# A change to a kernel

A Trainium2 kernel in raw Bass. Each change is traced through the code before it is run; then its result is given, and at the end why.

## The inputs

From the reference program:

~~~python
D_MODEL = 1024
BATCH = 1
SEQ = 256
DEPTH = 2
CHUNK = 64
MEM_LEN = 256
Q_BLOCK = 128
N_MIXERS = 2
DA_HEADS = 6
DA_HEAD_DIM = 64
DA_WIDTH = DA_HEADS * 2 * DA_HEAD_DIM
HG_HEADS = 6
HG_KEY_DIM = 128
HG_VAL_DIM = 128
HG_KEY_WIDTH = HG_HEADS * HG_KEY_DIM
HG_VAL_WIDTH = HG_HEADS * HG_VAL_DIM
MEM_HEADS = 4
MEM_HEAD_DIM = 64
MEM_WIDTH = MEM_HEADS * MEM_HEAD_DIM
MIX_WIDTH = DA_WIDTH + MEM_WIDTH
D_FF_DENSE = 2816
N_EXPERTS = 8
TOP_K = 2
D_FF_EXPERT = 3584
EPS = 1e-6
MASK_VALUE = -1e30
N_A = (DEPTH + 1) // 2
N_B = DEPTH // 2
F32 = jnp.float32
DEPTH_2 = 1
D_MIX = D_MODEL
GLA_HEADS = 4
GLA_DV = (D_MIX // 2) // GLA_HEADS
GLA_DK = GLA_DV // 2
GLA_GATE_RANK = 16
GLA_TAU = 16.0
GLA_CHUNK = 64
MOBA_HEADS = 8
MOBA_HD = (D_MIX - GLA_HEADS * GLA_DV) // MOBA_HEADS
MOBA_BLOCK = 256
MOBA_TOPK = 3
MOBA_QCHUNK = 8
REL_BUCKETS = 32
REL_MAX_DIST = 128
D_FF = 4 * D_MODEL
N_ADA = 6
GLA_QK_W = GLA_HEADS * GLA_DK
GLA_V_W = GLA_HEADS * GLA_DV
D_IN = sum(IN_WIDTHS)
def setup_inputs(seed=0):
    out = dict(first_inputs(seed))
    for name, value in second_inputs(seed + 1).items():
        if name != "x":
            out[name + "_2"] = value
    return out
def setup_inputs(seed=0):
    import zlib
    import numpy as np
    out = dict(_drawn_inputs(seed))
    spreads = {}
    factors = {'a_lam_k1': 3.059,
     'a_lam_q2': 3.217,
     'a_subln': 6.119,
     'a_mem_norm': 8.0,
     'b_norm_mix': 4.196,
     'b_out_norm': 8.0,
     'b_mem_norm': 8.0,
     'dense_norm': 4.298,
     'b_gla_gate_2': 3.188,
     'g_gla_out_2': 3.45,
     'moe_norm': 8.0}
    for name, (base, spread) in spreads.items():
        noise = np.random.default_rng([zlib.crc32(name.encode()), seed]).standard_normal(out[name].shape)
        drawn = base * np.exp(spread * noise) if base else spread * noise
        out[name] = __import__('jax').numpy.asarray(drawn.astype(out[name].dtype))
    for name, factor in factors.items():
        out[name] = (out[name] * factor).astype(out[name].dtype)
    return out
~~~

## The kernel

This version passes the check below. Parts that the changes do not touch are left out, as marked.

~~~python
from contextlib import ExitStack
import numpy as np
import concourse.bass as bass
from concourse import mybir
F32 = mybir.dt.float32
F32R = mybir.dt.float32r
BF16 = mybir.dt.bfloat16
I32 = mybir.dt.int32
U32 = mybir.dt.uint32
ALU = mybir.AluOpType
ACT = mybir.ActivationFunctionType
AX = mybir.AxisListType
P = 128
SEQ = 256
TILES = SEQ // P
D = 1024
# ... lines 17 to 27 left out
EXPERTS = 8
# ... lines 29 to 33 left out
GLA_RANK = 16
# ... lines 35 to 39 left out
N_ADA = 6
ADA_BUFFERS = 3
# ... lines 42 to 45 left out
HID = 256
# ... lines 47 to 59 left out
def constants():
# ... lines 61 to 66 left out
    for level in range(7):
        s, t = a[:, None] >> level, a[None, :] >> level
        c[:, C_TREE + (level + 1) * P:C_TREE + (level + 2) * P] = (t == s + 1) & (s % 2 == 0)
# ... lines 70 to 101 left out
def program(nc, A, consts, buckets, out, semaphores, numbers, known, stages, capacity):
# ... lines 103 to 114 left out
    with ctx:
# ... lines 116 to 134 left out
        sums = sb("sums", [P, 4, 4])
# ... lines 136 to 167 left out
        place = sb("place", [P, 2, TILES, EXPERTS], F32, over)
# ... lines 169 to 181 left out
        bank = [ctx.enter_context(nc.psum_tensor(f"bank{i}", [P, 512], F32)) for i in range(8)]
# ... lines 183 to 193 left out
        for name, blocks in (("kv_a", 1), ("kv_b", 1), ("a_in", 5), ("a_out", 2), ("b_in", 7), ("b_out", 2),
                             ("in_2", 7), ("out_2", 2)):
            B[name] = b
            b += blocks
        class Ring:
            def __init__(self, name, first=0, credit=0):
                self.first, self.credit = first, credit
                self.landed = [semaphore(f"{name}landed{i}") for i in range(RING)]
                self.hi = semaphore(f"{name}hi_ready")
                self.lo = semaphore(f"{name}lo_ready")
# ... lines 204 to 227 left out
        W_dense_up = A["dense_w_gate_up"].rearrange("l (k p) (two n) -> p (l k) two n", p=P, two=2)
        W_dense_down = wide(A["dense_w_down"])
        W_up = A["moe_w_gate_up"].rearrange("l e (k p) (two n) -> p (l e) k two n", p=P, two=2)
# ... lines 231 to 235 left out
        COLS = {"kv_a": columns(512), "kv_b": columns(512), "a_in": columns(3 * DA_W + 256),
                "a_out": columns(D), "b_in": columns(4 * HG_W + 256), "b_out": columns(D),
                "in_2": [(0, 512), (512, 512), (1024, 512), (1552, 512), (2064, 512), (2576, 512)],
                "out_2": columns(D)}
        def repeat(eng, n, body):
            with eng.Fori(0, n) as i:
                body(i)
        def rel_places():
            return work[0:BUCKETS + 1, 0:8], work[0:BUCKETS + 1, 8:520], work[0:8, 520:1032]
        def lam_place():
            return work[:, 1032:1288].rearrange("p (a n) -> p a n", a=4)
        def bias_place(i):
            return kv[:, i % 2].rearrange("p m (t s) -> p m t s", t=TILES)
        def part(buf, start, *dims):
            n = int(np.prod(dims))
            names = "abc"[:len(dims)]
            pattern = "p (" + " ".join(names) + ") -> p " + " ".join(names)
            return buf[:, start:start + n].rearrange(pattern, **dict(zip(names, dims)))
        class Pairs:
            def __init__(self, tag, n, qT, kT, q_cols, k_cols, probs, probsT, v, dv, first):
                self.tag, self.n, self.qT, self.kT = tag, n, qT, kT
                self.q_cols, self.k_cols = q_cols, k_cols
                self.probs, self.probsT, self.v, self.dv, self.first = probs, probsT, v, dv, first
        diff_bias = part(work, 7168, TILES, SEQ)
        diff_sum = part(work, 7680, 4, P)
        head_scratch = part(work, 8192, TILES, HG_W)
        diff = Pairs("diff", DA_HEADS, part(work, 0, DA_HEADS, SEQ), part(work, 1536, DA_HEADS, SEQ),
                     [proj[:, t, i * P:(i + 1) * P] for i in range(DA_HEADS) for t in range(TILES)],
                     [proj[:, t, DA_W + i * P:DA_W + (i + 1) * P] for i in range(DA_HEADS) for t in range(TILES)],
                     [part(work, 3072 + 1024 * k, 2, TILES, SEQ) for k in range(2)],
                     [part(work, 5120 + 1024 * k, 2, TILES, SEQ) for k in range(2)],
                     lambda i, m, t: proj[:, t, 2 * DA_W + i * P:2 * DA_W + (i + 1) * P], P, 0)
        def memory_pairs(tag, layer, q0):
            kvl = kv[:, layer]
            return Pairs(tag, MEM_PAIRS, part(work, 0, MEM_PAIRS, SEQ), part(work, 512, MEM_PAIRS, SEQ),
                         [proj[:, t, q0 + i * P:q0 + (i + 1) * P] for i in range(MEM_PAIRS) for t in range(TILES)],
                         [kvl[:, t, i * P:(i + 1) * P] for i in range(MEM_PAIRS) for t in range(TILES)],
                         [part(work, 3072 + 1024 * k, 2, TILES, SEQ) for k in range(2)],
                         [part(work, 5120 + 1024 * k, 2, TILES, SEQ) for k in range(2)],
                         lambda i, m, t: kvl[:, t, 256 + (2 * i + m) * 64:256 + (2 * i + m + 1) * 64], 64, 768)
        a_mem = memory_pairs("a_mem", 0, 3 * DA_W)
        b_mem = memory_pairs("b_mem", 1, 4 * HG_W)
        M0 = 3 * 512 + GLA_RANK
        moba = Pairs("moba", MOBA_PAIRS, part(work2, 0, MOBA_PAIRS, SEQ), part(work2, 1024, MOBA_PAIRS, SEQ),
                     [proj2[:, t, M0 + i * P:M0 + (i + 1) * P] for i in range(MOBA_PAIRS) for t in range(TILES)],
                     [proj2[:, t, M0 + 512 + i * P:M0 + 512 + (i + 1) * P] for i in range(MOBA_PAIRS) for t in range(TILES)],
                     [proj2[:, k, 0:1024].rearrange("p (m t s) -> p m t s", m=2, t=TILES) for k in range(2)],
                     [proj2[:, k, M0:M0 + 1024].rearrange("p (m t s) -> p m t s", m=2, t=TILES) for k in range(2)],
                     lambda i, m, t: proj2[:, t, M0 + 1024 + (2 * i + m) * 64:M0 + 1024 + (2 * i + m + 1) * 64], 64, 512)
        class Decayed:
            def __init__(self, tag, groups, per, place, keys, v, widths):
                self.tag, self.groups, self.per = tag, groups, per
# ... lines 288 to 296 stand in the diff
                self.widths = widths
                if per == 1:
# ... lines 299 to 304 stand in the diff
        hgrn = Decayed("hgrn", HG_HEADS, 1, work, proj[:, 0, 0:1536],
                       lambda h, t: proj[:, t, 2 * HG_W + h * P:2 * HG_W + (h + 1) * P], None)
        gla = Decayed("gla", GLA_HEADS // 2, 2, work2, proj2[:, 0, 0:512],
                      lambda h, t: proj2[:, t, 512 + h * P:512 + (h + 1) * P], None)
        LEVELS = 7
        def cross_banks(d):
            if d.per == 1:
                return [list(range(h, min(h + 4, d.heads))) for h in range(0, d.heads, 4)]
            return [list(range(hh, d.heads, d.per)) for hh in range(d.per)]
        def out_pieces(d):
            return [(t, h, min(4, d.heads - h)) for t in range(TILES) for h in range(0, d.heads, 4)]
        SCATTER = (1, 3, 6, 7)
        def gla_rankT():
            return work2[0:GLA_RANK, 3584:3840]
        class Loop:
            def __init__(self, name):
                self.gated = semaphore(f"{name}_gated")
                self.hidden = semaphore(f"{name}_hidden")
                self.turned = semaphore(f"{name}_hidden_turned")
                self.hid_hi = semaphore(f"{name}_hidden_hi")
                self.hid_lo = semaphore(f"{name}_hidden_lo")
        class ExpertLoop(Loop):
            def __init__(self, name):
                super().__init__(name)
                self.picked = semaphore(f"{name}_picked")
                self.pick_turned = semaphore(f"{name}_pick_turned")
                self.staged = semaphore(f"{name}_pick_staged")
                self.pickT = semaphore(f"{name}_pickT")
                self.gathered = semaphore(f"{name}_gathered")
                self.slots_hi = semaphore(f"{name}_slots_hi")
                self.slots_lo = semaphore(f"{name}_slots_lo")
                self.y_hi = semaphore(f"{name}_y_hi")
                self.y_lo = semaphore(f"{name}_y_lo")
                self.scattered = semaphore(f"{name}_scattered")
                self.added = semaphore(f"{name}_added")
        dense_loop = Loop("dense")
        expert_loop = ExpertLoop("expert")
        more_loop = ExpertLoop("more")
        ff_loop = Loop("ff")
        def ada_sums(pool):
            acc = part(work, 0, N_ADA, D)
            rows = part(work, N_ADA * D, ADA_BUFFERS, D)
            weights = wide(A["w_ada_2"])
            pool.wait_ge(*at("mix_a"))
            for a in range(N_ADA):
                pool.memset(acc[:, a, :], 0.0).then_inc(ada_ready, 1)
            pool.wait_ge(ada_ready, N_ADA)
            pool.dma_start(work[0:1, 0:N_ADA * D], A["b_ada_2"]).then_inc(ada_bias_in, 16)
            def load_row(k, n):
                pool.dma_start(rows[:, n % ADA_BUFFERS, :], weights[:, k + n // N_ADA, n % N_ADA * D:(n % N_ADA + 1) * D])\
                    .then_inc(ada_in[n % ADA_BUFFERS], 16)
            def row_block(k, last):
                for a in range(N_ADA):
                    ahead = a + ADA_BUFFERS - 1
                    if not last or ahead < N_ADA:
                        pool.wait_ge(ada_ready, N_ADA * k + N_ADA + a)
                        load_row(k, ahead)
                    pool.wait_ge(ada_in[a % ADA_BUFFERS], 32 * k + 16 * (a // ADA_BUFFERS + 1))
                    row = rows[:, a % ADA_BUFFERS, :]
                    pool.tensor_tensor(row, row, c_col[:, k:k + 1].broadcast_to([P, D]), ALU.mult).then_inc(ada_scaled, 1)
                    pool.wait_ge(ada_scaled, N_ADA * k + a + 1)
                    pool.wait_ge(ada_ready, N_ADA * k + a + 1)
                    pool.tensor_tensor(acc[:, a, :], acc[:, a, :], row, ALU.add).then_inc(ada_ready, 1)
            for n in range(ADA_BUFFERS - 1):
                load_row(0, n)
            pool.wait_ge(ada_bias_in, 16)
            pool.wait_ge(*at("ada", "c"))
            for k in range(KC):
                row_block(k, k == KC - 1)
            pool.wait_ge(ada_ready, N_ADA * (KC + 1))
            pool.dma_start(ada_parts, work[:, 0:N_ADA * D]).then_inc(ada_stored, 16)
        def tree_keys(pool, S, tag):
            d = hgrn if tag == "hgrn" else gla
            for level in range(2, LEVELS + 2):
                pool.wait_ge(*at(tag, "before", level))
# ... lines 380 to 387 stand in the diff
        NEXT_ROUND = FIRST_ROUND + RING
        TAIL = FIRST_ROUND + RING * EXPERT_ROUNDS
        NEXT_FIRST = TAIL + RING
        PER_EXPERT = 3 * EXPERT_STEPS // RING
        def expert_order(eng, first, rounds, tail, next_first):
            first()
            with eng.Fori(0, EXPERTS - 1) as e:
                with eng.Fori(0, EXPERT_ROUNDS - 1) as i:
                    rounds(e, i)
                tail(e, False)
                next_first(e)
            with eng.Fori(0, EXPERT_ROUNDS - 1) as i:
                rounds(EXPERTS - 1, i)
            tail(EXPERTS - 1, True)
        @block.sync
        def _(sp):
            def load(R, g, rounds, src, split):
                before = g - R.first - RING + 1 + R.credit
                if before > 0:
                    sp.wait_ge(R.hi, before + RING * rounds)
                    sp.wait_ge(R.lo, before + RING * rounds)
                dst = split(raw[:, g % RING, :])
                for n in range(2):
                    if split is two:
                        d, c = dst[:, :, n, :], src[:, :, n, :]
                    else:
                        k = dst.shape[1] // 2
                        d, c = dst[:, n * k:(n + 1) * k, :], src[:, n * k:(n + 1) * k, :]
                    sp.dma_start(d, c).then_inc(R.landed[g % RING], 16)
            def half(n):
                return lambda u: u[:, 0:4 * n].rearrange("p (k n) -> p k n", k=4)
            def load_block(name, j):
                c, n = COLS[name][j]
                for h in range(2):
                    load(ring, G[name] + 2 * j + h, 0, W[name][:, 4 * h:4 * h + 4, c:c + n], half(n))
            def two(u):
                return u.rearrange("p (k two n) -> p k two n", k=4, two=2)
            def down(u):
                return u.rearrange("p (k n) -> p k n", k=2)
            sp.dma_start(mix[:, :, :], A["mem"][0].rearrange("(t p) d -> p t d", p=P)).then_inc(loaded["mem"], 16)
            sp.dma_start(con[:, 0:P], consts[:, 0:P]).then_inc(loaded["ident"], 16)
            if have("memory"):
                load_block("kv_a", 0)
            sp.dma_start(x[:, :, :], A["x"][0].rearrange("(t p) d -> p t d", p=P)).then_inc(loaded["x"], 16)
            if have("memory"):
                load_block("kv_b", 0)
            for name in ("a_in", "a_out"):
                if have(name):
                    for j in range(len(COLS[name])):
                        load_block(name, j)
            if have("dense"):
                def dense_step(g, rounds, step, n):
                    for s in range(n):
                        for h in range(2):
                            load(ring, g + 2 * s + h, rounds,
                                 W_dense_up[:, 4 * h:4 * h + 4, :, bass.ds((step + s) * HID, HID)], two)
# ... lines 444 to 451 left out
            if have("experts"):
                def experts(R):
                    def up(g, rounds, e, step, h):
                        load(R, g, rounds, W_up[:, bass.ds(e, 1), 4 * h:4 * h + 4, :, bass.ds(step * HID, HID)]
                             .rearrange("p e k two n -> p (e k) two n"), two)
# ... lines 457 to 519 left out
        def _(pool):
# ... lines 521 to 545 left out
            for n, name in enumerate(("a_lam_q1", "a_lam_q2", "a_lam_k1", "a_lam_k2")):
# ... lines 547 to 554 left out
            pool.wait_ge(*at("rel rows"))
# ... lines 556 to 607 left out
        def _(act):
# ... lines 609 to 643 left out
            def product(name, dst, meanwhile=None):
# ... lines 645 to 650 left out
                for j, (c, n) in enumerate(COLS[name]):
# ... lines 652 to 687 left out
            def decayed_out(d):
                act.wait_ge(*at(d.tag, "level", LEVELS + 1))
                done = 0
                for b, heads in enumerate(cross_banks(d)):
                    n = len(heads)
# ... lines 693 to 696 left out
                for n, (t, h0, m) in enumerate(out_pieces(d)):
# ... lines 698 to 729 left out
            def prepare():
# ... lines 731 to 735 left out
                act.activation(rel_places()[2], bank[0][0:8, :], ACT.Copy).then_inc(S("rel rows"), 1)
# ... lines 737 to 777 left out
            if have("hgrn"):
# ... lines 779 to 782 left out
                for n in range(HG_W * TILES // 512):
                    act.wait_ge(*at("hgrn_f", "turned", n))
                    act.activation(flat(hgrn.after)[:, n * 512:(n + 1) * 512], bank[6 + n % 2][:, :], ACT.Sigmoid)
# ... lines 786 to 896 left out
            if have("gla"):
# ... lines 898 to 904 left out
                f = gla.after
# ... lines 906 to 951 left out
        def _(dve):
# ... lines 953 to 964 left out
            def gain_row(n, width=D):
                dve.wait_ge(gain_in[n % 2], 16 * (n // 2 + 1))
                return gain[:, n % 2, 0:width]
# ... lines 968 to 998 left out
            def product(name, added, gate=None):
# ... lines 1000 to 1011 left out
                for j, (c, n) in enumerate(COLS[name]):
# ... lines 1013 to 1018 left out
            def pairs(a, bias=None, scale=PAIR_SCALE):
                def scores(i):
# ... lines 1021 to 1026 left out
                    if bias == "rows":
# ... lines 1028 to 1047 left out
                def outputs(i):
# ... lines 1049 to 1058 left out
                    if a.tag == "diff":
                        dve.tensor_tensor(diff_sum, o.rearrange("p (j d) -> p j d", j=4),
                                          r.unsqueeze(2).broadcast_to([P, 4, a.dv]), ALU.mult).then_inc(S(), 1)
                        dve.wait_ge(*S.last())
                        dve.tensor_tensor(mix[:, :, i * P:(i + 1) * P], diff_sum[:, 0:2, :], diff_sum[:, 2:4, :],
                                          ALU.add).then_inc(S(a.tag, "out", i), 1)
                    else:
                        c = a.first + i * P
                        dve.tensor_tensor(mix[:, :, c:c + P].rearrange("p t (m d) -> p m t d", m=2),
                                          o.rearrange("p (m t d) -> p m t d", m=2, t=TILES),
                                          r.rearrange("p (m t) -> p m t", m=2).unsqueeze(3).broadcast_to([P, 2, TILES, a.dv]),
                                          ALU.mult).then_inc(S(a.tag, "out", i), 1)
                for i in range(a.n):
                    scores(i)
                    if i > 1:
                        outputs(i - 2)
                outputs(a.n - 2)
                outputs(a.n - 1)
            def head_norm(tag, heads, scratch, n, ready, factor=1.0, gate=None):
                w = heads * P
                m = mix[:, :, 0:w]
                m4 = m.rearrange("p t (h d) -> p t h d", h=heads)
                sq = headsq[:, 0:TILES * heads]
                dve.wait_ge(*ready)
                dve.tensor_tensor(scratch, m, m, ALU.mult).then_inc(S(), 1)
                dve.wait_ge(*S.last())
                dve.tensor_reduce(sq, scratch.rearrange("p t (h d) -> p (t h) d", h=heads), AX.X, ALU.add).then_inc(S(), 1)
                dve.wait_ge(*S.last())
                if TILES * heads < TILES * HG_HEADS:
                    dve.memset(headsq[:, TILES * heads:], 1.0)
                dve.tensor_scalar(sq, sq, 1.0 / P, EPS, ALU.mult, ALU.add).then_inc(S(tag, "head variance"), 1)
                dve.wait_ge(*at(tag, "head deviation"))
                dve.reciprocal(sq, sq).then_inc(S(), 1)
                dve.wait_ge(*S.last())
                if factor != 1.0:
                    dve.tensor_scalar(sq, sq, factor, None, ALU.mult).then_inc(S(), 1)
                    dve.wait_ge(*S.last())
                dve.tensor_tensor(m4, m4, sq.rearrange("p (t h) -> p t h", t=TILES).unsqueeze(3).broadcast_to([P, TILES, heads, P]),
                                  ALU.mult).then_inc(S(), 1)
                dve.wait_ge(*S.last())
                if tag == "gla":
                    g = gain_row(n, w)
                    o = dve.tensor_tensor(m, m, g.unsqueeze(1).broadcast_to([P, TILES, w]), ALU.mult)
                else:
                    g = gain_row(n, P)
                    o = dve.tensor_tensor(m4, m4, g.unsqueeze(1).unsqueeze(1).broadcast_to([P, TILES, heads, P]), ALU.mult)
                o.then_inc(S(tag, "head normed"), 1)
                S.also("gain used", n)
                if gate is not None:
                    dve.wait_ge(*S.last())
                    dve.wait_ge(*at(tag, "silu"))
# ... lines 1110 to 1140 stand in the diff
                        if level > 1:
                            dve.wait_ge(*at(tag, "keys", level))
                        dve.tensor_tensor(before[:, :, 0, :], before[:, :, 0, :],
                                          after[:, :, 1, n - 1:n].broadcast_to([P, nb, n]), ALU.mult)\
                           .then_inc(S(tag, "before", level + 1), 1)
                        dve.wait_ge(*S.last())
                        dve.tensor_tensor(after[:, :, 1, :], after[:, :, 1, :],
                                          after[:, :, 0, n - 1:n].broadcast_to([P, nb, n]), ALU.mult).then_inc(S(), 1)
                        dve.wait_ge(*S.last())
                    keep(level - 1)
                    dve.wait_ge(*S.last())
            def mlp_round(R, L, g, rounds, step, nt, n):
                def hidden(p):
                    for t in range(nt):
                        dve.wait_ge(L.gated, nt * (step + p) + t + 1)
                        dve.tensor_tensor(hid[:, p, t, :], gated[:, p, t, :], bank[2 * p + t][:, HID:2 * HID], ALU.mult)\
                           .then_inc(L.hidden, 1)
                def hidden_lo(p):
                    for t in range(nt):
                        dve.wait_ge(L.hid_hi, nt * (step + p) + t + 1)
                        dve.tensor_tensor(hid_lo[:, p, :, t * P:(t + 1) * P],
                                          bank[2 * p + t][:, 0:HID].rearrange("p (k s) -> p k s", k=2),
                                          f32(hid_hi[:, p, :, t * P:(t + 1) * P]), ALU.subtract).then_inc(L.hid_lo, 1)
                split_lo(R, g, rounds)
                split_lo(R, g + 1, rounds)
                split_lo(R, g + 2, rounds)
                hidden(0)
                if n == 2:
                    split_lo(R, g + 3, rounds)
                hidden_lo(0)
                if n == 2:
                    split_lo(R, g + 4, rounds)
                    hidden(1)
                    split_lo(R, g + 5, rounds)
                    hidden_lo(1)
            def add_mlp(label, units, gate=None):
                dve.wait_ge(ring.used, units)
                for t in range(TILES):
                    for n in range(2):
                        c = slice(n * 512, (n + 1) * 512)
                        y = bank[4 + 2 * t + n][:, :]
                        if gate is not None:
                            dve.tensor_tensor(mix[:, t, c], y, gate[:, c], ALU.mult).then_inc(S(), 1)
                            dve.wait_ge(*S.last())
                            y = mix[:, t, c]
                        o = dve.tensor_tensor(x[:, t, c], x[:, t, c], y, ALU.add)
                    o.then_inc(S(label, "added", t), 1)
            if have("memory"):
                S.stage("memory")
                norm("norm_kv_a", mix, proj, 0)
                g = gain_row(1)
# ... lines 1192 to 1250 left out
            if have("hgrn"):
# ... lines 1252 to 1256 left out
                low, high = (lb[:, n, :].unsqueeze(2).broadcast_to([P, HG_HEADS, SEQ]) for n in (2, 3))
                dve.tensor_tensor(hgrn.k, hgrn.k, high, ALU.mult).then_inc(S("hgrn", "k"), 1)
                dve.tensor_tensor(hgrn.after, hgrn.after, high, ALU.mult).then_inc(S(), 1)
                dve.wait_ge(*S.last())
                dve.tensor_tensor(hgrn.after, hgrn.after, low, ALU.add).then_inc(S(), 1)
                dve.wait_ge(*S.last())
                decayed(hgrn)
                head_norm("hgrn", HG_HEADS, part(work, 1024, TILES, HG_W), 6, at("hgrn", "out"),
# ... lines 1265 to 1273 left out
            if have("route"):
# ... lines 1275 to 1283 left out
                for t in range(TILES):
                    l = logits[:, t, :]
                    other = l.unsqueeze(1).broadcast_to([P, EXPERTS, EXPERTS])
                    own = l.unsqueeze(2).broadcast_to([P, EXPERTS, EXPERTS])
# ... lines 1288 to 1294 left out
                before = con[:, C_BEFORE:C_BEFORE + 64].unsqueeze(1).broadcast_to([P, TILES, 64])
# ... lines 1296 to 1312 left out
                for a, r in ((share, 2), (share2, 3)):
                    o = dve.tensor_tensor(a[:, :, :], a[:, :, :], ratio[:, r, :].unsqueeze(2).broadcast_to([P, TILES, EXPERTS]), ALU.mult)
# ... lines 1315 to 1322 left out
                dve.tensor_tensor(place[:, 0], order, share2[:, :, :], ALU.add)
                dve.tensor_copy(counts[:, 0:EXPERTS], bank[1][:, 2 * EXPERTS:3 * EXPERTS]).then_inc(S(), 1)
                dve.wait_ge(*S.last())
                dve.tensor_scalar(place[:, 1], place[:, 0], -float(capacity), None, ALU.add).then_inc(S(), 1)
                dve.tensor_reduce(counts[:, EXPERTS:EXPERTS + 1], counts[:, 0:EXPERTS], AX.X, ALU.max).then_inc(S(), 1)
                dve.wait_ge(*S.last())
                if capacity < P:
                    dve.tensor_scalar(share2[:, :, :], place[:, 0], capacity - 0.5, 1000.0, ALU.is_gt, ALU.mult).then_inc(S(), 1)
                    dve.wait_ge(*S.last())
                    dve.tensor_tensor(place[:, 0], place[:, 0], share2[:, :, :], ALU.add).then_inc(S(), 1)
# ... lines 1333 to 1336 left out
            if have("experts"):
                S.stage("experts")
                def experts(R, L, again):
# ... lines 1340 to 1347 left out
                    def pick_tokens(e):
                        for t in range(TILES):
                            o = dve.tensor_scalar(pick[:, t, :], con[:, C_IOTA:C_IOTA + P],
                                                  place[:, again, t, bass.ds(e, 1)], None, ALU.is_equal)
# ... lines 1352 to 1359 left out
                    def add(e, j):
                        t, c = j // 2, slice(j % 2 * 512, (j % 2 + 1) * 512)
# ... lines 1362 to 1400 left out
                    def tail(e, last):
# ... lines 1402 to 1421 left out
                        for k in range(2):
                            c = slice(k * 512, (k + 1) * 512)
# ... lines 1424 to 1452 left out
            if have("gla"):
# ... lines 1454 to 1457 left out
                head_norm("gla", GLA_HEADS, part(work2, 2048, TILES, GLA_W), 10, at("gla", "out"),
                          gate=proj2[:, :, 1024:1536])
            if have("moba"):
                S.stage("moba")
                pairs(moba, "rows")
# ... lines 1463 to 1511 left out
        def _(pe):
            S = Signals("tensor", semaphore, numbers)
            S.stage("prep")
            def consume(R, g, rounds, products, between=None):
# ... lines 1516 to 1518 left out
                for out_, terms, start, stop in products:
                    for n, (hi, lo, c, w) in enumerate(terms):
                        pe.matmul(out_, hi, w_hi[:, s, c:c + w], start=(start and n == 0), stop=False, skip_group_check=True)
                        mm = pe.matmul(out_, lo, w_hi[:, s, c:c + w], start=False, stop=False, skip_group_check=True)
                mm.then_inc(R.hi_used, 1)
# ... lines 1524 to 1526 left out
                for out_, terms, start, stop in products:
                    for n, (hi, lo, c, w) in enumerate(terms):
                        mm = pe.matmul(out_, hi, w_lo[:, s, c:c + w], start=False, stop=(stop and n == len(terms) - 1),
                                       skip_group_check=True)
                mm.then_inc(R.used, 1)
# ... lines 1532 to 1534 left out
            def turn(tag, blocks, ready, rows=P):
                pe.wait_ge(*ready)
                for n in range(0, len(blocks), 4):
# ... lines 1538 to 1540 left out
                    for c, b in enumerate(blocks[n:n + 4]):
                        mm = pe.transpose(bank[6 + j % 2][:, c * P:(c + 1) * P], b, ident)
                    mm.then_inc(S(tag, "turned", j), 1)
# ... lines 1544 to 1548 left out
            def product(name, tag):
                for j, (c, n) in enumerate(COLS[name]):
# ... lines 1551 to 1554 left out
                        if j == 0:
                            pe.wait_ge(*at(tag, "taken", 2 * h + 1))
                        consume(ring, G[name] + 2 * j + h, 0,
                                [(bank[2 * (b % 3) + t][:, 0:n], columns_terms(h, t, n), h == 0, h == 1) for t in range(TILES)])
            def pairs(a, ready):
                turn(a.tag + "_q", a.q_cols, ready)
                last = (len(a.q_cols) - 1) // 4
                for j in range(max(0, last - 1), last + 1):
                    pe.wait_ge(*at(a.tag + "_q", "taken", j))
                turn(a.tag + "_k", a.k_cols, ready)
                pe.wait_ge(*at(a.tag + "_k", "taken", last))
                def scores(i):
                    k = i % 2
                    if i >= 2:
                        pe.wait_ge(*at(a.tag, "biased", i - 2))
                    for t in range(TILES):
                        for m in range(2):
                            r = slice(64 * m, 64 * m + 64)
                            mm = pe.matmul(bank[2 * k + m][:, t * SEQ:(t + 1) * SEQ], a.qT[r, i, t * P:(t + 1) * P],
                                           a.kT[r, i, :], start=True, stop=True)
                    mm.then_inc(S(a.tag, "scores", i), 1)
                def values(i):
                    k = i % 2
                    pe.wait_ge(*at(a.tag, "probsT", i))
                    if i >= 2:
                        pe.wait_ge(*at(a.tag, "out", i - 2))
                    for m in range(2):
                        for t in range(TILES):
                            j = 2 * m + t
                            for s in range(TILES):
                                mm = pe.matmul(bank[6 + k][:, j * a.dv:(j + 1) * a.dv],
                                               a.probsT[k][:, m, s, t * P:(t + 1) * P], a.v(i, m, s),
                                               start=(s == 0), stop=(s == TILES - 1))
                    mm.then_inc(S(a.tag, "values", i), 1)
                scores(0)
                for i in range(a.n):
                    if i + 1 < a.n:
                        scores(i + 1)
                    pe.wait_ge(*at(a.tag, "exp", i))
                    if i > 0:
                        pe.wait_ge(*at(a.tag, "probsT", i - 1))
                    for m in range(2):
                        for s in range(TILES):
                            for t in range(TILES):
                                mm = pe.transpose(bank[4 + m][:, s * SEQ + t * P:s * SEQ + (t + 1) * P],
                                                  a.probs[i % 2][:, m, t, s * P:(s + 1) * P], ident)
                    mm.then_inc(S(a.tag, "turned", i), 1)
                    if i > 0:
                        values(i - 1)
                values(a.n - 1)
            def decayed(d, ready):
# ... lines 1606 to 1612 stand in the diff
                    if level >= 2:
# ... lines 1614 to 1628 stand in the diff
                where = {h: n for n, h in enumerate(h for heads in cross_banks(d) for h in heads)}
                for b, (t, h0, n) in enumerate(out_pieces(d)):
                    for j in range(n):
# ... lines 1632 to 1638 stand in the diff
            def seed(banks):
                for b in banks:
                    pe.matmul(bank[b][:, :], zero[:, :], con[:, 0:SEQ].bitcast(BF16), start=True, stop=False,
                              skip_group_check=True)
            def mlp_round(R, L, g, rounds, step, nt, n, xs, tag=None):
                def up(p, h):
                    consume(R, g + 2 * p + h, rounds,
                            [(bank[2 * p + t][:, :], [(xs(0, 4 * h + k, t), xs(1, 4 * h + k, t), k * 512, 512) for k in range(4)],
                              h == 0, h == 1) for t in range(nt)])
                def turn_hidden(p):
                    for t in range(nt):
                        pe.wait_ge(L.hidden, nt * (step + p) + t + 1)
                        for k in range(2):
                            mm = pe.transpose(bank[2 * p + t][:, k * P:(k + 1) * P], hid[:, p, t, k * P:(k + 1) * P], ident)
                        mm.then_inc(L.turned, 1)
                def down(p, between=None):
                    pe.wait_ge(L.hid_lo, nt * (step + p) + nt)
                    consume(R, g + 2 * n + p, rounds,
                            [(bank[4 + 2 * t + c][:, :], [(hid_hi[:, p, k, t * P:(t + 1) * P], hid_lo[:, p, k, t * P:(t + 1) * P],
                                                           k * D + c * 512, 512) for k in range(2)], False, False)
                             for t in range(nt) for c in range(2)], between)
                if tag is not None:
                    pe.wait_ge(*at(tag, "taken", 1))
                up(0, 0)
                if tag is not None:
                    pe.wait_ge(*at(tag, "taken", 2))
                    pe.wait_ge(*at(tag, "taken", 3))
                    seed(range(4, 8))
                up(0, 1)
                if n == 2:
                    up(1, 0)
                turn_hidden(0)
                if n == 2:
                    up(1, 1)
                    down(0, lambda: turn_hidden(1))
                    down(1)
                else:
                    down(0)
            def model_xs(half, k, t):
                return (hT_hi, hT_lo)[half][:, k, t * P:(t + 1) * P]
            if have("memory"):
                S.stage("memory")
                pe.wait_ge(loaded["ident"], 16)
                turn_split("norm_kv_a", proj, at("norm_kv_a", "h"))
                product("kv_a", "norm_kv_a")
                turn_split("norm_kv_b", proj[:, :, D:2 * D], at("norm_kv_b", "h"))
                product("kv_b", "norm_kv_b")
            if have("a_in"):
                S.stage("a_in")
                relx, onehot, _ = rel_places()
                pe.wait_ge(loaded["rel"], 32)
# ... lines 1690 to 1693 left out
                pe.wait_ge(*at("rel rows"))
# ... lines 1695 to 1733 left out
            if have("route"):
# ... lines 1735 to 1738 left out
                for t in range(TILES):
                    for k in range(KC):
                        for half in range(2):
                            mm = pe.matmul(bank[0][:, t * EXPERTS:(t + 1) * EXPERTS], model_xs(half, k, t).bitcast(F32),
                                           w_router[:, k, :], start=(k == 0 and half == 0), stop=(k == KC - 1 and half == 1))
                mm.then_inc(S("route", "logits"), 1)
# ... lines 1745 to 1748 left out
                for c, terms in enumerate((((later, 0),), ((ones[:, :], 0), (later, 1)), ((ones[:, :], 0), (ones[:, :], 1)))):
                    for n, (w, t) in enumerate(terms):
                        mm = pe.matmul(bank[1][:, c * EXPERTS:(c + 1) * EXPERTS], w, chosen[:, t, :],
                                       start=(n == 0), stop=(n == len(terms) - 1))
                mm.then_inc(S("route", "order"), 1)
            if have("experts"):
                S.stage("experts")
                pe.wait_ge(*at("route", "h_lo"))
                def experts(R, L):
# ... lines 1758 to 1760 left out
                    def turn_hidden(p, step):
                        pe.wait_ge(L.hidden, step + 1)
                        for k in range(2):
                            mm = pe.transpose(bank[2 * p][:, k * P:(k + 1) * P], hid[:, p, 0, k * P:(k + 1) * P], ident)
                        mm.then_inc(L.turned, 1)
# ... lines 1766 to 1770 left out
                    def gather(n):
                        pe.wait_ge(L.picked, n)
                        for half, banks in ((moe_h_hi, (6, 7)), (moe_h_lo, (1, 3))):
                            for k in range(KC):
                                for t in range(TILES):
                                    mm = pe.matmul(bank[banks[k // 4]][:, k % 4 * P:(k % 4 + 1) * P],
                                                   half[:, t, k * P:(k + 1) * P], pick[:, t, :], start=(t == 0), stop=(t == 1))
                            mm.then_inc(L.gathered, 1)
                    def turn_pick(n):
                        pe.wait_ge(L.slots_lo, n)
                        for t in range(TILES):
                            mm = pe.transpose(bank[1][:, t * P:(t + 1) * P], pick[:, t, :].bitcast(F32), ident)
                        mm.then_inc(L.pick_turned, 1)
                    def scatter(e):
                        pe.wait_ge(L.y_lo, e + 1)
                        pe.wait_ge(L.pickT, e + 1)
                        for t in range(TILES):
                            for k in range(2):
                                o = bank[SCATTER[2 * t + k]][:, :]
                                pe.matmul(o, pickT[:, t, :], y_hi[:, k * 512:(k + 1) * 512], start=True, stop=False)
                                mm = pe.matmul(o, pickT[:, t, :], y_lo[:, k * 512:(k + 1) * 512], start=False, stop=True)
                        mm.then_inc(L.scattered, 1)
# ... lines 1793 to 1863 left out
            if have("gla"):
# ... lines 1865 to 1870 left out
                for t in range(TILES):
                    mm = pe.transpose(bank[6][0:GLA_RANK, t * P:(t + 1) * P], proj2[:, t, 1536:1552], ident)
                mm.then_inc(S("gla", "rank turned"), 1)
                pe.wait_ge(*at("gla", "rankT"))
                pe.wait_ge(loaded["wgate"], 16)
                for grp in range(2):
                    mm = pe.matmul(bank[7][:, grp * SEQ:(grp + 1) * SEQ], w_gate[:, grp * P:(grp + 1) * P], gla_rankT(),
                                   start=True, stop=True)
                mm.then_inc(S("gla", "gate"), 1)
# ... lines 1880 to 1887 left out
            if have("ff_2"):
# ... lines 1889 to 1897 left out
                def turn_hidden(p, step):
                    pe.wait_ge(ff_loop.hidden, step + 1)
                    for t in range(TILES):
                        for k in range(2):
                            mm = pe.transpose(bank[p][:, t * HID + k * P:t * HID + (k + 1) * P], hid2[:, p, t, k * P:(k + 1) * P], ident)
                    mm.then_inc(ff_loop.turned, 1)
# ... lines 1904 to 1948 left out
~~~

## The check

Each version is built for the chip and then run in the instruction-level simulator with its race detector on. The run must end, and the outputs must be finite and agree with the reference within bounds. A version can fail by a data race, a semaphore race, a deadlock, NaN or inf, wrong values, a read of memory that it has not written, or a refusal by the build. The simulator fills memory that was never written with NaN and refuses most reads of bytes that still belong to an earlier tile.

## Change 1, to the kernel above

~~~diff
--- before.py
+++ after.py
@@ -288,9 +288,10 @@
                 self.heads = groups * per
                 n = groups * SEQ
                 self.q, self.k, self.after, self.before = (part(place, i * n, groups, SEQ) for i in range(4))
-                self.att = [part(place, 4 * n + i * 512, 4, P) for i in range(self.heads * TILES // 4)]
+                self.per_bank = 8 // per
+                self.att = part(place, 4 * n, self.heads * TILES, P)
                 self.cross = part(place, 4 * n + self.heads * TILES * P, self.heads, P)
-                self.dq = [z[:, 0:n].rearrange("p (g s) -> p g s", g=groups)
+                self.dq = [z[:, 0:n // 2].rearrange("p (g s) -> p g s", g=groups)
                            for z in (mix[:, :, :].rearrange("p t d -> p (t d)"), plain[:, 1])]
                 self.dk = [z[:, 0:n].rearrange("p (g s) -> p g s", g=groups) for z in (keys, plain[:, 0])]
                 self.v = v
@@ -299,6 +300,14 @@
                     self.outs = [(h, t) for h in range(self.heads) for t in range(TILES)]
                 else:
                     self.outs = [(per * g + hh, t) for hh in range(per) for g in range(groups) for t in range(TILES)]
+            def blocks(self, buf, level, which):
+                n = 1 << (level - 1)
+                return buf.rearrange("p g (b two n) -> p (g b) two n", two=2, n=n)[:, :, which, :]
+            def level_place(self, level, n):
+                if level == 0:
+                    return bank[n // 4][:, n % 4 * P:(n % 4 + 1) * P]
+                half, m = P // 2, self.per_bank
+                return bank[3 * (level % 2) + n // m][:, n % m * half:(n % m + 1) * half]
             def rows(self, h):
                 n = P // self.per
                 return slice((h % self.per) * n, (h % self.per + 1) * n)
@@ -380,8 +389,8 @@
                 if level > 3:
                     pool.wait_ge(*at(tag, "level", level - 2))
                 o, a, b = d.dk[level % 2], d.k, d.before
-                if level > LEVELS:
-                    o, a, b = (z[:, :, 0:P] for z in (o, a, b))
+                if level > 3:
+                    o, a, b = (d.blocks(z, level, 0) for z in (o, a, b))
                 pool.tensor_tensor(o, a, b, ALU.mult).then_inc(S(tag, "keys", level), 1)
         assert EXPERT_STEPS % 2 == 0 and EXPERT_STEPS * 3 % RING == 0
         FIRST_ROUND = G["experts"] + 2
@@ -1110,31 +1119,36 @@
                     dve.tensor_tensor(m, m, gate, ALU.mult).then_inc(S(), 1)
             def decayed_start(d):
                 dve.memset(d.before, 1.0)
-                for a in d.att:
-                    z = dve.memset(a, 0.0)
-                z.then_inc(S(), 1)
+                dve.memset(d.att, 0.0).then_inc(S(), 1)
                 dve.wait_ge(*S.last())
             def decayed(d):
                 tag = d.tag
                 def keep(level):
                     dve.wait_ge(*at(tag, "level", level))
                     mask = con[:, C_TREE + level * P:C_TREE + (level + 1) * P].bitcast(U32)
-                    for b, a in enumerate(d.att):
-                        o = dve.copy_predicated(a, mask.unsqueeze(1).broadcast_to([P, 4, P]),
-                                                bank[3 * (level % 2) + b][:, :].rearrange("p (a b) -> p a b", b=P))
+                    count = d.heads * TILES
+                    if level == 0:
+                        for b in range(count // 4):
+                            o = dve.copy_predicated(d.att[:, 4 * b:4 * b + 4, :], mask.unsqueeze(1).broadcast_to([P, 4, P]),
+                                                    bank[b][:, :].rearrange("p (a b) -> p a b", b=P))
+                    else:
+                        half, n = P // 2, 1 << (level - 1)
+                        odd = mask.rearrange("p (b two n) -> p b two n", two=2, n=n)[:, :, 1, :]
+                        for b in range(0, count, d.per_bank):
+                            m = min(d.per_bank, count - b)
+                            o = dve.copy_predicated(
+                                d.att[:, b:b + m, :].rearrange("p a (b two n) -> p a b two n", two=2, n=n)[:, :, :, 1, :],
+                                odd.unsqueeze(1).broadcast_to([P, m, half // n, n]),
+                                bank[3 * (level % 2) + b // d.per_bank][:, 0:m * half].rearrange("p (a b n) -> p a b n", a=m, n=n))
                     o.then_inc(S(tag, "kept", level), 1)
                 dve.wait_ge(*at(tag + "_q", "taken", d.groups // 2 - 1))
                 for level in range(1, LEVELS + 2):
                     if level > 2:
                         dve.wait_ge(*at(tag, "level", level - 2))
-                    dq = d.dq[level % 2]
+                    n = 1 << (level - 1)
+                    dve.tensor_tensor(d.dq[level % 2].rearrange("p g (b n) -> p (g b) n", n=n), d.blocks(d.q, level, 1),
+                                      d.blocks(d.after, level, 1), ALU.mult).then_inc(S(tag, "queries", level), 1)
                     if level <= LEVELS:
-                        dve.tensor_tensor(dq, d.q, d.after, ALU.mult).then_inc(S(tag, "queries", level), 1)
-                    else:
-                        dve.tensor_tensor(dq[:, :, P:SEQ], d.q[:, :, P:SEQ], d.after[:, :, P:SEQ], ALU.mult)\
-                           .then_inc(S(tag, "queries", level), 1)
-                    if level <= LEVELS:
-                        n = 1 << (level - 1)
                         before, after = (z.rearrange("p g (b two n) -> p (g b) two n", two=2, n=n)
                                          for z in (d.before, d.after))
                         nb = d.groups * SEQ // (2 * n)
@@ -1606,7 +1620,7 @@
                 tag = d.tag
                 for level in range(LEVELS + 2):
                     dk = d.dk[level % 2] if level > 1 else d.k
-                    dq = d.dq[level % 2] if level > 0 else d.q
+                    dq, width = (d.dq[level % 2], P // 2) if level > 0 else (d.q, P)
                     pe.wait_ge(*(at(tag, "queries", level) if level > 0 else ready))
                     if level > 1:
                         pe.wait_ge(*at(tag, "keys", level))
@@ -1614,15 +1628,15 @@
                         pe.wait_ge(*at(tag, "kept", level - 2))
                     if level <= LEVELS:
                         for n, (h, t) in enumerate(d.outs):
-                            r, c = d.rows(h), slice(t * P, (t + 1) * P)
-                            mm = pe.matmul(bank[3 * (level % 2) + n // 4][:, n % 4 * P:(n % 4 + 1) * P],
-                                           dk[r, h // d.per, c], dq[r, h // d.per, c], start=True, stop=True)
+                            r = d.rows(h)
+                            mm = pe.matmul(d.level_place(level, n), dk[r, h // d.per, t * P:(t + 1) * P],
+                                           dq[r, h // d.per, t * width:(t + 1) * width], start=True, stop=True)
                     else:
                         for b, heads in enumerate(cross_banks(d)):
                             for n, h in enumerate(heads):
                                 r = d.rows(h)
                                 mm = pe.matmul(bank[b][:, n * P:(n + 1) * P], dk[r, h // d.per, 0:P],
-                                               dq[r, h // d.per, P:SEQ], start=True, stop=True)
+                                               dq[r, h // d.per, :], start=True, stop=True)
                     mm.then_inc(S(tag, "level", level), 1)
                 pe.wait_ge(*at(tag, "cross"))
                 pe.wait_ge(*at(tag, "kept", LEVELS))
@@ -1632,7 +1646,7 @@
                         h = h0 + j
                         o = bank[b][:, j * P:(j + 1) * P]
                         i = d.outs.index((h, t))
-                        mm = pe.matmul(o, d.att[i // 4][:, i % 4, :], d.v(h, t), start=True, stop=(t == 0))
+                        mm = pe.matmul(o, d.att[:, i, :], d.v(h, t), start=True, stop=(t == 0))
                         if t > 0:
                             mm = pe.matmul(o, d.cross[:, where[h], :], d.v(h, 0), start=False, stop=True)
                 mm.then_inc(S(tag, "products"), 1)
~~~

### Trace

1. The hunks in order.
 - Decayed setup: `att` becomes one view instead of a list, `per_bank = 8 // per` is added, and `dq` shrinks to `n // 2` columns.
 - New methods: `blocks` picks even or odd blocks; `level_place` gives PSUM columns in banks 0.. or 3.. .
 - Pool `tree_keys`: above level 3 only even blocks of `dk` are written.
 - `decayed_start`: one memset covers `att`.
 - DVE `keep`: full width at level 0, odd query columns only above it.
 - DVE queries: odd blocks of `q * after` are packed into `dq`.
 - PE levels: moving width is 128 at level 0 and 64 after it; the cross level reads all of `dq`.
 - PE products: `d.att[:, i, :]`.

2. Sizes. For hgrn, groups 6 and per 1 give heads 6, n = 1536, `per_bank` 8. The old list held 12 // 4 = 3 views of 512 from 6144, ending at 7680. The new `att` is 12*128 = 1536 from 6144, also ending at 7680, where `cross` starts. For gla, n = 512, heads 4, `per_bank` 4; `att` covers 2048..3072 and `cross` starts at 3072. `dq` is 768 = 6*128 for hgrn and 256 = 2*128 for gla, a prefix of the former place. No new memory is touched. The single memset covers every `att` element, and `S.last()` is waited before use.

3. Query packing, `d.dq[level % 2].rearrange("p g (b n) -> p (g b) n", n=n)`. At level 1, n=1: the output is [P, 768, 1] and `blocks(d.q, 1, 1)` is [P, 6*128, 1] with step 2. At level 4, n=8: output [P, 6*16, 8], source 6*16 blocks with step 16. At level 7, n=64: [P, 12, 64]. At level 8, n=128: [P, 6, 128], the source being columns 128..255 of each group. Merging (g b) is uniform, since 256 = b*2n in the source and 128 = b*n in the output. Up to level 7 a pair of blocks is at most 128 wide, so tile t's odd queries are exactly packed columns t*64..t*64+63. The PE slice `t * width` with width 64 matches.

4. Do the tree masks select only odd query blocks? For mask index `level`, `constants` shifts by level-1 and sets `(t == s + 1) & (s % 2 == 0)`, with s on rows and t on columns. Thus t is odd, and the block size is 1 << (level-1), the same n as in `keep`. The matmul has `dk` stationary, so output partitions are keys and columns are queries. Every set mask column is in `odd`; the dropped columns had mask 0. No contribution is lost.

5. `keep` shapes, hgrn level 3, n=4. At b=0, m=8: the destination is `att[:, 0:8]` odd blocks [P, 8, 16, 4], the mask is [P, 16, 4] broadcast to [P, 8, 16, 4], and the source is 512 PSUM columns [P, 8, 16, 4]. At b=8, m=4: 256 columns of the second bank. `level_place` puts n=8 at bank 4 column 0 and n=11 at columns 192..255, inside the 256 read. For gla, m=4 and 256 columns in each of two banks. At level 0, `bank[n // 4]` agrees with `bank[b]` and `att[:, 4b:4b+4]`. At level 7 the shape is [P, m, 1, 64]. All columns read were written by that level's matmuls.

6. Is the wider pattern legal? It has partition plus three free dimensions. The Trainium skill page on SBUF gives an operand as one start address with step and count pairs in a 4-D layout, with partitions from dim 0 alone; dim 0 here still steps partitions. For DVE, `head_norm` already has three unmergeable free dimensions (tile step 1024, head step 128, innermost 1). The predicated copy itself is seen only with two before, which leaves a small residual risk. Its only PSUM operand is the source; mask and destination lie in SBUF. Destination and source are 4-byte words.

7. Pool keys. Level 2 writes all of `dk[0]` and level 3 all of `dk[1]`, as the restriction is `level > 3`. Level 4 then writes even blocks of size 8 in `dk[0]`, odd blocks keeping level 2's finite values. PE still loads all 128 key columns, so nothing unwritten is read. Do stale keys reach `att`? They become odd-s output rows, where the mask is zero. At level 8, `blocks(z, 8, 0)` is columns 0:128, and the cross matmul reads `dk[..., 0:P]`. The level 4 overwrite follows `at(tag, "level", 2)`, so PE has finished with level 2's buffer.

8. Ordering on `before` and `after`. DVE rewrites `before` only after `keys, level` for level above 1. At level 1 no keys are computed, because PE uses `d.k` for `level > 1` false. The queries read `after`; the rewrite of `after` follows a wait on `S.last()`, taken by a later instruction of the same vector stream, so the query read is finished. The next level's query read follows the wait after that rewrite. Moving `n` out of the `if` keeps it defined for `nb`; the `n` in `keep` is local to that function.

9. `dq` reuse. Level 3 overwrites `dq[1]` after waiting on level 1's matmuls; level 8 overwrites `dq[0]` after level 6. PE waits `queries, level` for the level it reads. Level 8 leaves 128 columns per group and PE takes them all, giving the required `n * P` wide cross blocks.

10. PSUM banks. Level 0 uses banks 0..2 (hgrn) or 0..1 (gla); odd levels 3..4; even levels 0..1. PE at level 2 waits `kept, 0`, and at level 8 waits `kept, 6` before refilling banks 0 and 1. DVE reading level 1's banks 3 and 4 is beside PE writing 0 and 1, never the same bank. Products wait `cross` and `kept, LEVELS`, so bank 3 from level 7 is free. Each matmul pair is complete with start and stop, so the PSUM page's bit clearing disturbs no open group.

11. Row tiles in gla. The two heads of a group use rows 0..63 and 64..127. The skill's PSUM page warns that different row tiles must not write one bank at once. `outs` lists hh=0 first: n = 0..3 are hh 0, n = 4..7 are hh 1. With `per_bank` 4 they go to banks 3*(level%2) and 3*(level%2)+1, so the split is kept. Packing eight per bank would have mixed them, but `8 // per` prevents it.

12. Counts and waits. Each `queries`, `keys`, `level` and `kept` signal is still raised once; `keep(level - 1)` remains in the loop body for level 8, giving `kept, 7`. The single queries instruction replaces the two alternatives with the same signal name. No cycle is added: `keep(0)` needs PE level 0, which needs only `ready`.

13. Products read `att[:, i, :]`, where i = 4*(i//4) + i%4 of the old list, the same bytes. Even query columns not copied at a level hold zero or earlier levels' entries, exactly as before.

14. Weighing. No fault is found on ordering, coverage or values. The riskiest new access is the predicated copy from packed PSUM columns into odd `att` columns; its addresses close through `level_place` and the `odd` mask, and the gla row tile hazard closes through `self.per_bank = 8 // per`. The forecast is a pass, with a small remainder for the builder's handling of the three-free-dimension predicated copy.

Verdict before the run: it passes the check (chance of passing: 91 in 100).

### Result

The version passed the check. It also gave the right result on a Trainium2 chip.

## Why change 1 passed

A near version failed with a data race:

~~~text
PsumBankConflict: PSUM bank conflict (core 0): PE WRITE(bank3) and the earlier PE WRITE(bank3) both use PSUM bank 3, partitions 0-31, and nothing orders them: the earlier instruction is PE instruction #7250 and engine PE is only synchronized with PE instructions through #7238. PSUM collision: two Tensor Engine matmuls from different row tiles (stationary operands at SBUF partitions 0 and 64, tiling mode 64x128) write the same PSUM bank quadrant (partitions 0-127 and 0-127) without ordering. The PE array runs different row tiles of one tiling mode concurrently; on trn2 this is NRT error 1004 (PSUM_COLLISION) at 4 or more fp32 columns per matmul and silently wrong sums at 1-2 columns.
[cut]
~~~

From that version to this one:

~~~diff
--- before.py
+++ after.py
@@ -289,4 +289,5 @@
                 n = groups * SEQ
                 self.q, self.k, self.after, self.before = (part(place, i * n, groups, SEQ) for i in range(4))
+                self.per_bank = 8 // per
                 self.att = part(place, 4 * n, self.heads * TILES, P)
                 self.cross = part(place, 4 * n + self.heads * TILES * P, self.heads, P)
@@ -306,6 +307,6 @@
                 if level == 0:
                     return bank[n // 4][:, n % 4 * P:(n % 4 + 1) * P]
-                half = P // 2
-                return bank[3 * (level % 2) + n // 8][:, n % 8 * half:(n % 8 + 1) * half]
+                half, m = P // 2, self.per_bank
+                return bank[3 * (level % 2) + n // m][:, n % m * half:(n % m + 1) * half]
             def rows(self, h):
                 n = P // self.per
@@ -1134,10 +1135,10 @@
                         half, n = P // 2, 1 << (level - 1)
                         odd = mask.rearrange("p (b two n) -> p b two n", two=2, n=n)[:, :, 1, :]
-                        for b in range(0, count, 8):
-                            m = min(8, count - b)
+                        for b in range(0, count, d.per_bank):
+                            m = min(d.per_bank, count - b)
                             o = dve.copy_predicated(
                                 d.att[:, b:b + m, :].rearrange("p a (b two n) -> p a b two n", two=2, n=n)[:, :, :, 1, :],
                                 odd.unsqueeze(1).broadcast_to([P, m, half // n, n]),
-                                bank[3 * (level % 2) + b // 8][:, 0:m * half].rearrange("p (a b n) -> p a b n", a=m, n=n))
+                                bank[3 * (level % 2) + b // d.per_bank][:, 0:m * half].rearrange("p (a b n) -> p a b n", a=m, n=n))
                     o.then_inc(S(tag, "kept", level), 1)
                 dve.wait_ge(*at(tag + "_q", "taken", d.groups // 2 - 1))
~~~

The place most likely to break is gla's packing of narrow level outputs. With `per` = 2, `d.rows(h)` puts the two heads of a group at partitions 0..63 and 64..127, so their matmuls come from different row tiles. The Trainium skill's PSUM page and the message both give the deciding rule: matmuls of different row tiles of one tiling mode must not write one bank quadrant unordered.

`outs` lists the four outputs of `hh` 0 first, then four of `hh` 1. The near version's `n // 8` sent all eight to one bank, bank 3 on odd levels. Nothing orders n = 3 before n = 4, and the message reports just that: two PE writes to bank 3, stationary operands at partitions 0 and 64. It does not name the level; an odd gla level is likely.

Here `self.per_bank = 8 // per` gives 4, and `bank[3 * (level % 2) + n // m]` sends n = 0..3 to bank 3 and n = 4..7 to bank 4, or to banks 0 and 1 on even levels. `keep` steps by the same `d.per_bank`, so it reads what was written. The kernel before the change had the same split through `n // 4`. For hgrn, `per` = 1 and each matmul uses all 128 rows, so eight outputs may share a bank.

The trace in hindsight. The forecast was right. Step 11 decided it: it listed `outs` as n = 0..3 for `hh` 0 and n = 4..7 for `hh` 1, and said eight per bank would mix them, which the near version's message confirms. Steps 3 to 5 close the values: the packed odd queries, the mask's odd columns and the 512 and 256 columns read all recount. One supporting statement of step 6 is false: in `head_norm` the head step of 128 equals the innermost length of 128, so those two dimensions of `m4` merge and `m4` is no precedent for three unmergeable free dimensions. The DVE write in `pairs` to `mix[:, :, c:c + P].rearrange("p t (m d) -> p m t d", m=2)`, with steps 64, 1024 and 1, is one. The open doubt of steps 6 and 14, the predicated copy with three free dimensions, rested on a guess about the builder; the simulator pass settles that it builds, and the separate chip run that it gives the right result there.

To carry over. When narrower matmul outputs are packed more densely into PSUM, list which stationary start partition feeds each bank: outputs from different row tiles of one tiling mode must not share a bank quadrant without an ordering between them, and the reader must use the same packing count.
